# A change to a kernel

A Trainium2 kernel in raw Bass. Each change is traced through the code before it is run; then its result is given, and at the end why.

## The inputs

From the reference program:

~~~python
D_MODEL = 1024
BATCH = 1
SEQ = 256
DEPTH = 2
N_MIXERS = 4
PLE_DIM = 256
EPS = 1e-6
DSA_PATTERNS = ((128, 1), (512, 4), (2048, 16))
DSA_GROUPS = len(DSA_PATTERNS)
DSA_HEADS = 8
DSA_HEAD_DIM = D_MODEL // DSA_HEADS
DSA_IN = DSA_GROUPS * 3 * DSA_HEADS * DSA_HEAD_DIM
MLA_HEADS = D_MODEL // 64
MLA_Q_LORA = D_MODEL // 4
MLA_KV_LORA = D_MODEL // 8
MLA_NOPE = 64
MLA_ROPE = 32
MLA_V = 64
MLA_IN = MLA_Q_LORA + MLA_KV_LORA + MLA_ROPE
MLA_THETA = 10000.0
Q_BLOCK = 128
RET_HEADS = D_MODEL // 256
RET_QK = 256
RET_V = 512
RET_IN = RET_HEADS * (2 * RET_QK + 2 * RET_V)
RET_CHUNK = 128
RET_THETA = 10000.0
SSD_D_INNER = 2 * D_MODEL
SSD_HEAD_DIM = 64
SSD_HEADS = SSD_D_INNER // SSD_HEAD_DIM
SSD_GROUPS = 4
SSD_HEADS_PER_GROUP = SSD_HEADS // SSD_GROUPS
SSD_STATE = 128
SSD_CONV = 4
SSD_CONV_DIM = SSD_D_INNER + 2 * SSD_GROUPS * SSD_STATE
SSD_IN = SSD_D_INNER + SSD_CONV_DIM + SSD_HEADS
SSD_CHUNK = 128
MOE_GROUPS = 4
MOE_EXPERTS_PER_GROUP = 8
~~~

The reference program's inputs, by name, type and shape:

~~~text
x: float32 [1, 256, 1024]
p: float32 [2, 1, 256, 256]
norm_mix: float32 [2, 1024]
norm_moe: float32 [2, 1024]
norm_ple: float32 [2, 1024]
norm_final: float32 [1024]
dsa_w_in: float32 [1024, 9216]
dsa_w_out: float32 [1024, 1024]
mla_w_in: float32 [1024, 416]
mla_q_norm: float32 [256]
mla_w_qb: float32 [256, 1536]
mla_kv_norm: float32 [128]
mla_w_kvb: float32 [128, 2048]
mla_w_out: float32 [1024, 1024]
ret_w_in: float32 [1024, 6144]
ret_gn_w: float32 [2048]
ret_w_out: float32 [2048, 1024]
ssd_w_in: float32 [1024, 5152]
ssd_conv_w: float32 [4, 3072]
ssd_conv_b: float32 [3072]
ssd_dt_bias: float32 [32]
ssd_A_log: float32 [32]
ssd_D: float32 [32]
ssd_norm_w: float32 [2048]
ssd_w_out: float32 [2048, 1024]
moe_w_group: float32 [2, 1024, 4]
moe_b_group: float32 [2, 4]
moe_w_expert: float32 [2, 1024, 32]
moe_b_expert: float32 [2, 32]
moe_w_gate: float32 [2, 32, 1024, 512]
moe_w_up: float32 [2, 32, 1024, 512]
moe_w_down: float32 [2, 32, 512, 1024]
ple_w: float32 [2, 256, 1024]
ple_w_gate: float32 [2, 1024, 1024]
~~~

## The kernel

This version passes the check below. Parts that the changes do not touch are left out, as marked.

~~~python
from contextlib import ExitStack
import numpy as np
import concourse.bass as bass
from concourse import mybir
F32 = mybir.dt.float32
F32R = mybir.dt.float32r
I32 = mybir.dt.int32
U32 = mybir.dt.uint32
ALU = mybir.AluOpType
ACT = mybir.ActivationFunctionType
AX = mybir.AxisListType
P = 128
T = 256
TC = T // P
D = 1024
KD = D // P
EPS = 1e-6
BIG = 1.0e30
GROUPS, HEADS, DH = 3, 8, 128
PATTERNS = ((128, 1), (512, 4), (2048, 16))
DSA_SCALE = DH ** -0.5
CLASSES = 4
# ... lines 23 to 26 left out
MH, NOPE, ROPE, MV = 16, 64, 32, 64
QK = NOPE + ROPE
QL, KVL = 256, 128
MLA_IN = QL + KVL + ROPE
MLA_SCALE = QK ** -0.5
HALF = ROPE // 2
# ... lines 33 to 41 left out
PLE = 256
# ... lines 43 to 59 left out
class Tiles:
    DSA_OUT = 0
    MOE = [DSA_OUT + 2, 0]
    PLE = [MOE[0] + 3 * NE, 0]
    MLA = PLE[0] + 2
# ... lines 65 to 84 left out
    def used(t):
        if t < Tiles.MOE[0]:
            return "mix_out", TC + 1 + t - Tiles.DSA_OUT
        if Tiles.MLA <= t < Tiles.MLA_OUT:
            return ("lat_ready", "q_ready", "mv_ready")[t - Tiles.MLA], TC
# ... lines 90 to 98 left out
C_SLOT = C_SLOPE + GROUPS * HEADS
C_EID = C_SLOT + NGRP
C_GID = C_EID + NE
# ... lines 102 to 108 stand in the diff
W_ROUTER = W_KVG + 1
W_END = W_ROUTER + 2 * KD
def shape_constants():
# ... lines 112 to 120 left out
    c[:, C_SLOPE:C_SLOPE + n] = (slopes / DSA_SCALE).reshape(GROUPS, HEADS).T.reshape(1, n)
# ... lines 122 to 124 left out
    inv = 10000.0 ** (-np.arange(HALF, dtype=np.float32) / HALF)
    ang = (np.arange(T, dtype=np.float32)[:, None] * inv.astype(np.float32)).reshape(TC, P, HALF).transpose(1, 0, 2)
    c[:, C_COS:C_COS + TC * HALF] = np.cos(ang).reshape(P, -1)
    c[:, C_SIN:C_SIN + TC * HALF] = np.sin(ang).reshape(P, -1)
    return c
def distance_table():
    token = CLASSES * (np.arange(T) % (T // CLASSES)) + np.arange(T) // (T // CLASSES)
    d = np.zeros((P, TC, 4 * P), np.float32)
    for c in range(TC):
        own = slice(c * P, (c + 1) * P)
        for g, (window, dil) in enumerate(PATTERNS):
# ... lines 136 to 147 left out
        self.base, self.before, self.per = it * per, self.n, per
# ... lines 149 to 151 left out
def build(nc, x, out, consts, distances, gains, routers, rows, p_t, dsa_w_in, dsa_w_out, mla_w_in, mla_w_qb,
          mla_w_kvb, mla_w_out, moe_w_gate, moe_w_up, moe_w_down, ple_w, ple_w_gate):
    ctx = ExitStack()
    with ctx:
# ... lines 156 to 158 left out
        def S(name):
            if name not in sems:
                sems[name] = ctx.enter_context(nc.semaphore(name))
            return sems[name]
# ... lines 163 to 168 left out
        x_sb = sb("x_sb", [P, TC, D])
        hs, hs_at = sb_at("hs", [P, TC, KD, P])
        hT, hT_at = sb_at("hT", [P, KD, T])
        cst = sb("cst", [P, C_END])
        wts = sb("wts", [P, W_END])
        small = sb("small", [P, 256])
# ... lines 175 to 178 left out
        ps = ctx.enter_context(nc.psum_tensor("ps", [P, 8, 512], F32))
        ident = cst[:, C_ID:C_ID + P]
        def part(ap, at, *dims):
            n = 1
            for d in dims:
                n *= d
            v = ap[:, at:at + n]
            if len(dims) == 2:
                v = v.rearrange("p (a b) -> p a b", b=dims[1])
            elif len(dims) == 3:
                v = v.rearrange("p (a b c) -> p a b c", b=dims[1], c=dims[2])
            return v
        def scratch(at, *dims):
            return part(scr, at, *dims)
        def tile(t, k, n, at=0):
            return ring[:, Tiles.slot(t), :][:, at:at + k * n].rearrange("p (k n) -> p k n", n=n)
        landed = [S(f"landed_{s}") for s in range(RING)]
        landed_dsa = [S(f"landed_dsa_{s}") for s in range(2 * DTILES)]
        def wait_tile(eng, t, more=0):
            eng.wait_ge(landed[Tiles.slot(t)], 16 * (Tiles.fills(t) + more))
# ... lines 199 to 209 left out
        w_qk = [[part(ring_flat, qk_at(par, g), KD, 2 * DH) for g in range(GROUPS)] for par in range(2)]
        w_v = [part(ring_flat, v_at(par), KD, GROUPS * DH) for par in range(2)]
# ... lines 212 to 227 left out
        m_lat = scratch(11264, TC, MLA_IN)
        m_kr = scratch(12096, TC, QK)
        hs_flat = hs[:, :, :, :].rearrange("p c k t -> p (c k t)")
        m_qlT = part(hs_flat, 0, QL // P, T)
# ... lines 232 to 237 stand in the diff
        e_xT = [scratch(2304, KD, P), scratch(3328, KD, P)]
        e_wide = scratch(0, KD, 512)
        e_wide_d = scratch(0, FF // P, D)
        e_y = scratch(4352, D)
# ... lines 242 to 255 left out
        p_w = scratch(9224, TC, D)
        g_hi = [one_pass(f"g_hi_{n}", scr_at, 4096 * n, KD, 512) for n in range(2)]
        g_lo = [[one_pass(f"g_lo_{l}_{n}", ring_at, SLOT * Tiles.slot(Tiles.PLE[l] + n), KD, 512) for n in range(2)]
                for l in range(2)]
# ... lines 260 to 265 stand in the diff
        f_gain = scratch(11272, D)
        ss = part(small, 0, TC, 2)
        rstd = small[:, 134:136]
# ... lines 269 to 276 stand in the diff
        gp8 = part(small, 40, TC, 8)
        gm8 = part(small, 56, TC, 8)
        ev8 = part(small, 72, TC, 8)
        ngm = small[:, 88:90]
        gsum = small[:, 90:92]
        eg4 = small[:, 92:96]
        gif = small[:, 96:98]
        ef = part(small, 98, TC, 2)
        dif = small[:, 102:104]
        rr = part(small, 104, TC, 2)
        fits = part(small, 108, TC, 2)
        wgt = part(small, 112, TC, 2)
        wov = part(small, 116, TC, 2)
        slot_of = part(small, 120, TC, 2)
        cmax = small[:, 124:125]
        w_in = part(small, 128, TC, 2)
        den1 = small[:, 132:134]
        ones = small[:, 136:137]
        m_t = [[m_rope_k[:, 4 * c + n, :] for n in range(4)] for c in range(TC)]
        gi8 = part(small_u, 0, TC, 8)
        ei8 = part(small_u, 16, TC, 8)
        def bank(b, *dims):
            v = ps[:, b, :]
            return v if not dims else part(v, 0, *dims)
        junk_pd, junk_pa = [bank(4 + 2 * c) for c in range(TC)], [bank(5 + 2 * c) for c in range(TC)]
# ... lines 302 to 315 left out
        def _(sp):
# ... lines 317 to 320 left out
            def load(t, src, k, n):
                wait_free(t)
                sp.dma_start(tile(t, k, n), src).then_inc(landed[Tiles.slot(t)], 16)
# ... lines 324 to 338 left out
            for c in range(TC):
                sp.dma_start(x_sb[:, c, :], x[0, c * P:(c + 1) * P, :]).then_inc(S(f"x_in_{c}"), 16)
# ... lines 341 to 360 left out
            def load_experts(l):
# ... lines 362 to 364 left out
                sp.dma_start(x_sb[:, :, :], ple_w[l].rearrange("(k p) n -> p k n", p=P)).then_inc(S("p_in"), 16)
# ... lines 366 to 370 left out
            def load_ple(l):
                for n in range(2):
                    load(Tiles.PLE[l] + n, ple_gate_v[l][n], KD, 512)
# ... lines 374 to 386 left out
                            sp.dma_start(e_wide_d if j == 2 else e_wide, expert_weights(l, e, j) if j == 2 else
                                         wide.rearrange("e (k p) n -> p (e k) n", p=P)
                                         ).then_inc(S(f"o_landed{l}"), 16)
# ... lines 390 to 396 stand in the diff
                load(Tiles.MLA_OUT + n, mla_out_v[n], KD, 512)
            load_experts(1)
            load_overflow(1)
            load_ple(1)
            for c in range(TC):
                for n in range(2):
                    sp.wait_ge(S("final_d" if n else "final_a"), c + 1)
                    sp.dma_start(out[0, c * P:(c + 1) * P, 512 * n:512 * n + 512], x_sb[:, c, 512 * n:512 * n + 512]
# ... lines 405 to 407 left out
        def _(pool):
            pool.dma_start(wts[:, :], gains).then_inc(S("wts_in"), 16)
# ... lines 410 to 415 left out
            for l in range(2):
# ... lines 417 to 421 left out
                pool.tensor_tensor(r_w, r_w, part(wts, W_ROUTER + KD * l, KD).unsqueeze(2).to_broadcast([P, KD, NR]),
# ... lines 423 to 427 left out
                if l == 1:
                    pool.dma_start(f_gain, rows[0:1, 2 * NR:2 * NR + D].partition_broadcast(P)
# ... lines 430 to 434 left out
        def wait_x(eng, i, c, n):
            if i == 0:
                eng.wait_ge(S(f"x_in_{c}"), 16)
            else:
                at = 2 * c + n if i in (1, 4) else 2 * n + c
                eng.wait_ge(S("x_added"), 4 * {1: 0, 3: 1, 4: 2, 6: 3}[i] + at + 1)
        @block.scalar
        def _(act):
            def table(func):
                at = next(spare)
                act.activation(small[0:1, at:at + 1], ones[0:1, :], func)
            def square(i, c):
                wait_x(act, i, c, 1)
                act.activation((junk_a if i in (0, 1, 4) else junk_pa)[c], x_sb[:, c, 512:D], ACT.Square, accum_out=ss[:, c, 1:2]).then_inc(S("sq_a"), 1)
            def scale(i, c):
                act.activation(hs[:, c, 4:8, :], x_sb[:, c, :].rearrange("p (t k) -> p k t", k=KD)[:, 4:8, :],
                               ACT.Copy, scale=rstd[:, c:c + 1]).then_inc(S("hs_a"), 1)
            def norm_chunk(i, c):
                square(i, c)
                act.wait_ge(S("var_ready"), TC * i + c + 1)
                act.activation(root[:, c:c + 1], root[:, c:c + 1], ACT.Sqrt, scale=1.0 / D).then_inc(S("root_ready"), 1)
# ... lines 456 to 468 stand in the diff
                n = GROUPS * h + g
                alone = 16 if (par, g) == (0, 0) else 0
                act.wait_ge(landed_dsa[DTILES * par + g], dsa_fills(h, par, 2) - alone)
                if not first:
                    act.wait_ge(S("qk_ready"), n - 1)
                act.copy(w_qk_hi[(GROUPS * par + g) % 2], w_qk[par][g]).then_inc(S("w_qk_high"), 1)
            def high_v(h, par, first=False):
# ... lines 476 to 478 left out
                act.copy(w_v_hi, w_v[par]).then_inc(S("w_v_high"), 1)
            def copy_qk(h, g, buf, first=False):
# ... lines 481 to 483 left out
                act.copy(a_qk[buf][:, g, :], bank(proj_bank(buf, g))).then_inc(S("qk_copied"), 1)
            def attend(h):
                act.wait_ge(S("nmx_ready"), h + 1)
                for c in range(TC):
                    act.activation(a_s[:, c, :], a_s[:, c, :], ACT.Exp, bias=a_nmx[:, c:c + 1], scale=DSA_SCALE,
                                   accum_out=a_den[:, c:c + 1]).then_inc(S("e_ready"), 1)
            def copy_pT(h):
                act.wait_ge(S("pT_ready"), TC * h + 1)
                act.copy(a_pT[:, 0:4, :], bank(5, 4, P)).then_inc(S("pT_copied_a"), 1)
            def copy_o(h):
                act.wait_ge(S("o_ready"), h + 1)
                act.copy(a_o[:, bass.ds(h, 1), :].rearrange("p h (i r) -> p (h i) r", r=CLASSES),
                         in_order(bank(7)[:, 0:T])).then_inc(S("o_copied"), 1)
            def step(h_att, h_proj, buf, first=False, last=False):
# ... lines 498 to 505 left out
                else:
                    act.wait_ge(S("v_ready"), TC * (HEADS - 1))
                    for n in range(2):
                        wait_tile(act, Tiles.DSA_OUT + n)
                        act.copy(w_out_hi[n], tile(Tiles.DSA_OUT + n, KD, 512)).then_inc(S("w_out_high"), 1)
# ... lines 511 to 514 left out
                if last:
                    act.wait_ge(S("o_copied"), HEADS - 1)
                    act.copy(a_o_hi[:, 0:HEADS - 1, :], a_o[:, 0:HEADS - 1, :]).then_inc(S("o_high"), 1)
# ... lines 518 to 523 left out
            act.wait_ge(S("hT_ready"), 2)
            high_hT(0, 0)
            act.wait_ge(S("first_q_in"), 16)
            act.copy(w_qk_hi[0][:, :, 0:DH], w_qk[0][0][:, :, 0:DH]).then_inc(S("first_q_high"), 1)
            act.wait_ge(S("hT_turned"), 4)
            high_hT(0, 1).then_inc(S("hT_high"), 1)
            act.wait_ge(S("hT_ready"), 4)
# ... lines 531 to 533 left out
            act.copy(w_qk_hi[0][:, :, DH:2 * DH], w_qk[0][0][:, :, DH:2 * DH]).then_inc(S("w_qk_high"), 1)
# ... lines 535 to 553 left out
            def experts(l):
                for c in range(TC):
                    act.wait_ge(S("ngm_ready"), 2 * l + c + 1)
                    act.activation(eg4, r_lg[:, c, 0:NG], ACT.Exp, bias=ngm[:, c:c + 1],
                                   accum_out=gsum[:, c:c + 1]).then_inc(S("gsum_ready"), 1)
# ... lines 559 to 562 left out
                with act.Fori(0, ITERS) as it:
                    for i in range(BODY):
# ... lines 565 to 575 left out
                        if i == GE:
                            act.wait_ge(S("pw_ready"), ITERS * l + it + 1)
                            act.copy(p_w[:, :, bass.ds(T * it, T)], bank(7, TC, T)).then_inc(S("pw_copied"), 1)
                act.wait_ge(S("flag_ready"), l + 1)
                count = act.value_load(flag[0:1, l:l + 1], min_val=0, max_val=T)
                with act.If(count > CAP):
                    with act.Fori(0, NE) as e:
                        for c in range(TC):
                            act.wait_ge(S(f"o_gate{l}"), TC * e + c + 1)
                            act.activation(o_sil[:, c, :], bank(4 + c), ACT.Silu,
                                           scale=rstd[:, c:c + 1]).then_inc(S(f"o_silu{l}"), 1)
                    act.wait_ge(S(f"o_down{l}"), NE + 1)
            def final(c):
                act.wait_ge(S("x_gained"), c + 1)
                act.wait_ge(S("rstd_ready"), 6 * TC + c + 1)
                act.activation(x_sb[:, c, 0:512], p_w[:, c, 0:512], ACT.Copy, scale=rstd[:, c:c + 1]
                               ).then_inc(S("final_a"), 1)
            def ple(l):
                i = 3 * l + 2
                gain = part(wts, W_GAIN + i * KD, KD)
                def high_gate(n, ks):
                    t = Tiles.PLE[l] + n
                    wait_tile(act, t)
                    for k in ks:
                        act.activation(g_hi[n][:, k, :], tile(t, KD, 512)[:, k, :], ACT.Copy,
                                       scale=gain[:, k:k + 1]).then_inc(S("g_high"), 1)
                def take_x(c):
                    act.wait_ge(S("scattered" if c else "scattered_0"), (NGRP + c) * (l + 1))
                    act.copy(x_sb[:, c, 512:D], bank(2 * c + 1)).then_inc(S("y_taken_a"), 1)
                def sigmoid(c, n):
                    act.wait_ge(S("pg_ready"), GATES * l + 2 * n + c + 1)
                    act.activation(p_sig[:, c, 512 * n:512 * n + 512], bank(2 * c + n), ACT.Sigmoid,
                                   scale=rstd[:, c:c + 1]).then_inc(S("sig_ready"), 1)
# ... lines 609 to 611 left out
                for c in range(TC):
                    for b in range(2):
                        act.wait_ge(S("hT_turned"), 4 * i + 2 * c + b + 1)
                        act.copy(hT_hi[:, c, 4 * b:4 * b + 4, :], bank(4 + 2 * c + b, 4, P)).then_inc(S("hT_high"), 1)
                high_gate(0, range(EARLY, KD))
                high_gate(1, range(KD))
                table(ACT.Sqrt)
                act.wait_ge(S("var_ready"), TC * i + TC)
# ... lines 620 to 648 stand in the diff
            experts(0)
            ple(0)
            for c in range(TC):
                act.wait_ge(S("lat_ready"), c + 1)
# ... lines 653 to 660 stand in the diff
            act.wait_ge(S("q_ready"), 2)
            act.copy(m_q[:, 1, :], ps[:, 0:3, :].rearrange("p a b -> p (a b)")).then_inc(S("q_copied_a"), 1)
            for j in range(MH // 2):
                act.wait_ge(S("k_ready"), j + 1)
                act.copy(m_kT[0:NOPE, 2 * j, :], bank(3 + 4 * (j % 2))[0:NOPE, 0:T]).then_inc(S("k_copied"), 1)
            def m_exps(j):
                act.wait_ge(S("m_nmx"), j + 1)
                for h2 in range(2):
                    for c, (a, b) in enumerate(((0, P), (P, 3 * P))):
                        ins = act.activation(m_s[j % 3][:, h2, a:b], m_s[j % 3][:, h2, a:b], ACT.Exp,
                                             bias=m_nmx[j % 3][:, c, h2:h2 + 1], scale=MLA_SCALE,
                                             accum_out=m_den[j % 3][:, c, h2:h2 + 1])
                ins.then_inc(S("m_exp"), 1)
            def m_copy_o(j):
                act.wait_ge(S("m_o_ready"), j + 1)
                act.copy(m_o[:, j, :], bank(4)[:, 0:T]).then_inc(S("m_o_copied"), 1)
            table(ACT.Exp)
            for j in range(1, MH // 2, 2):
                act.wait_ge(S("qT_ready"), j + 1)
                act.copy(m_qT[0:QK, 2 * j:2 * j + 2, :], bank(7, 2, T)[0:QK, :, :]).then_inc(S("qT_copied_a"), 1)
                if j in (5, 7):
                    m_exps((j - 5) // 2)
            for j in range(MH // 2):
                act.wait_ge(S("m_pT_ready"), j + 1)
                act.copy(m_pT[j % 2][:, 1, :], bank(3)[:, 0:384]).then_inc(S("m_pT_copied_a"), 1)
# ... lines 686 to 690 left out
            table(ACT.Sqrt)
# ... lines 692 to 694 left out
            ple(1)
        @block.vector
        def _(dve):
            link = Link(dve, S("dve_link"))
            def square(i, c):
                wait_x(dve, i, c, 0)
                dve.tensor_tensor_reduce(out=(junk_d if i in (0, 1, 4) else junk_pd)[c], in0=x_sb[:, c, 0:512], in1=x_sb[:, c, 0:512], scale=1.0,
                                         scalar=0.0, op0=ALU.mult, op1=ALU.add,
# ... lines 703 to 709 stand in the diff
            def unroot(i, a, b):
                dve.wait_ge(S("root_ready"), TC * i + b)
                dve.reciprocal(rstd[:, a:b], root[:, a:b]).then_inc(S("rstd_ready"), b - a)
                dve.wait_ge(S("rstd_ready"), TC * i + b)
            def scale(i, c):
                dve.tensor_scalar(hs[:, c, 0:4, :], x_sb[:, c, :].rearrange("p (t k) -> p k t", k=KD)[:, 0:4, :],
                                  rstd[:, c:c + 1], None, ALU.mult).then_inc(S("hs_d"), 1)
            def gains_on(i, c):
                if i == 0:
                    dve.wait_ge(S("wts_in"), 16)
                gain = part(wts, W_GAIN + i * KD, KD)
                for b in range(2):
                    dve.wait_ge(S("hT_turned"), 4 * i + 2 * c + b + 1)
                    if i == 0:
                        for k in range(4 * b, 4 * b + 4):
                            ins = dve.tensor_scalar(by_class(hT[:, k:k + 1, :], c)[:, 0, :, :],
                                                    bank(4 + 2 * c + b, 4, P)[:, k % 4, :].rearrange(
                                                        "p (i r) -> p r i", r=CLASSES), gain[:, k:k + 1], None, ALU.mult)
                        ins.then_inc(S("hT_ready"), 1)
                    else:
# ... lines 730 to 737 stand in the diff
                dve.tensor_tensor(w_qk_lo[par][g], w_qk[par][g],
                                  w_qk_hi[(GROUPS * par + g) % 2].bitcast(F32), ALU.subtract).then_inc(S("w_qk_low"), 1)
            def low_v(h, par):
# ... lines 741 to 750 left out
            def softmax_head(h):
                dve.wait_ge(S("s_ready"), h + 1)
                for g in range(GROUPS):
                    slope = cst[:, bass.ds(C_SLOPE + GROUPS * h + g, 1)]
                    cols = slice(SEEN_AT[g], SEEN_AT[g] + SEEN[g])
                    for c in range(TC):
                        ins = dve.scalar_tensor_tensor(out=a_s[:, c, cols], in0=a_dist[:, c, cols], scalar=slope,
                                                       in1=bank(2 + c)[:, cols], op0=ALU.mult, op1=ALU.add)
                ins.then_inc(S("s_taken"), 1)
                dve.wait_ge(S("s_taken"), h + 1)
                link(dve.tensor_reduce(a_mx, a_s, AX.X, ALU.max))
                dve.tensor_scalar(a_nmx, a_mx, -DSA_SCALE, None, ALU.mult).then_inc(S("nmx_ready"), 1)
            def softmax_tail(h):
                dve.wait_ge(S("e_ready"), 2 * h + 2)
                link(dve.reciprocal(a_den, a_den))
# ... lines 766 to 810 left out
            with dve.Fori(0, HEADS // 2 - 2) as it:
                link.enter(it, 4)
                step(2 * it + 1, 2 * it + 2, 0)
                step(2 * it + 2, 2 * it + 3, 1)
            link.leave(HEADS // 2 - 2)
            step(HEADS - 3, HEADS - 2, 0)
            step(HEADS - 2, HEADS - 1, 1, last=True)
# ... lines 818 to 821 left out
            last = a_o_hi[:, HEADS - 1, :].bitcast(F32).rearrange("p (i r) -> p i r", r=CLASSES)
            dve.tensor_tensor(a_o_lo[:, HEADS - 1, :].rearrange("p (i r) -> p i r", r=CLASSES), in_order(bank(7)[:, 0:T]),
                              last, ALU.subtract).then_inc(S("o_low"), 1)
            def add_mixed(l):
                def add(c, n):
                    dve.wait_ge(S("mix_out"), 4 * l + 2 * c + n + 1)
                    x_half = x_sb[:, c, 512 * n:512 * n + 512]
                    dve.tensor_tensor(x_half, x_half, bank(mix_bank(l, c, n)), ALU.add).then_inc(S("x_added"), 1)
                return add
# ... lines 831 to 837 stand in the diff
                if c == 0:
                    dve.wait_ge(S("bias_in"), 16)
                    dve.wait_ge(S("fills"), 2)
# ... lines 841 to 843 left out
                dve.scalar_tensor_tensor(out=r_lg[:, c, :], in0=lg, scalar=root_of, in1=bias, op0=ALU.mult, op1=ALU.add)
                link(dve.scalar_tensor_tensor(out=gp8[:, c, 0:NG], in0=lg[:, 0:NG], scalar=root_of, in1=bias[:, 0:NG],
                                              op0=ALU.mult, op1=ALU.add))
                link(dve.max(gm8[:, c, :], gp8[:, c, :]))
                dve.tensor_scalar(ngm[:, c:c + 1], gm8[:, c, 0:1], -1.0, None, ALU.mult).then_inc(S("ngm_ready"), 1)
                link(dve.max_index(gi8[:, c, :], gm8[:, c, :], gp8[:, c, :]))
                link(dve.tensor_copy(gif[:, c:c + 1], gi8[:, c, 0:1]))
                link(dve.tensor_scalar(r_em[:, c, :], cst[:, C_GID:C_GID + NE], gif[:, c:c + 1], BIG,
                                       ALU.is_equal, ALU.mult))
                link(dve.scalar_tensor_tensor(out=r_em[:, c, :], in0=r_em[:, c, :], scalar=-BIG,
                                              in1=r_lg[:, c, NG:NR], op0=ALU.add, op1=ALU.add))
                link(dve.max(ev8[:, c, :], r_em[:, c, :]))
                link(dve.max_index(ei8[:, c, :], ev8[:, c, :], r_em[:, c, :]))
                link(dve.tensor_copy(ef[:, c, :], ei8[:, c, 0:2]))
                for a, m in enumerate((r_m0, r_m1)):
                    ins = dve.tensor_scalar(m[:, c, :], cst[:, C_EID:C_EID + NE], ef[:, c, a:a + 1], None, ALU.is_equal)
                link(ins)
                dve.tensor_tensor(r_m[:, c, :], r_m0[:, c, :], r_m1[:, c, :], ALU.add).then_inc(S("choice_ready"), 1)
            def one_hot(c, grp):
                slots = e_iota[:, bass.ds(P * grp, P)]
                link(dve.tensor_scalar(e_oneh[:, c, :], slots, slot_of[:, c, 0:1], None, ALU.is_equal))
# ... lines 865 to 882 left out
            def weigh_choices(l):
# ... lines 884 to 887 left out
                link(dve.tensor_tensor(w_in[:, :, 1], w_in[:, :, 0], dif, ALU.mult))
                link(dve.tensor_tensor(wgt, w_in, fits, ALU.mult))
                link(dve.tensor_tensor(wov, w_in, wgt, ALU.subtract))
            def spilled(l):
                dve.wait_ge(S("counts_ready"), l + 1)
                link(dve.tensor_reduce(cmax[0:1, :], bank(7)[0:1, 0:NE], AX.X, ALU.max))
                dve.tensor_copy(flag[0:1, l:l + 1], cmax[0:1, :]).then_inc(S("flag_ready"), 1)
                for c in range(TC):
                    link(dve.tensor_scalar(r_wo[:, c, :], r_m0[:, c, :], wov[:, c, 0:1], None, ALU.mult))
                    link(dve.scalar_tensor_tensor(out=r_wo[:, c, :], in0=r_m1[:, c, :], scalar=wov[:, c, 1:2],
                                                  in1=r_wo[:, c, :], op0=ALU.mult, op1=ALU.add))
            def overflow_rows(l):
# ... lines 900 to 903 left out
                gain = part(wts, W_ROUTER + KD * l, KD)
                dve.tensor_tensor(hT[:, :, :], hT[:, :, :], gain.unsqueeze(2).to_broadcast([P, KD, T]), ALU.mult).then_inc(S(f"o_x{l}"), 1)
            def take_gathered(l, grp, half, buf, src=bank(7, 4, P)):
                gain = part(wts, W_GAIN + (3 * l + 1) * KD, KD)
# ... lines 908 to 911 left out
            def experts(l):
                i, add = 3 * l + 1, add_mixed(l)
                add(0, 0)
                add(0, 1)
# ... lines 916 to 927 stand in the diff
                choose(l, 1)
                dve.tensor_tensor(dif, ev8[:, :, 1], ev8[:, :, 0], ALU.subtract).then_inc(S("dif_ready"), 1)
                place(l, 1)
# ... lines 931 to 934 left out
                with dve.Fori(0, ITERS) as it:
                    link.enter(it, BODY + (1 + TC) * BODY // GE)
                    for i in range(BODY):
# ... lines 938 to 941 left out
                        link(dve.tensor_tensor(e_h.rearrange("p (j m) -> p m j", j=FF // P),
# ... lines 943 to 960 left out
                        if i % GE == 2:
# ... lines 962 to 967 left out
                            dve.tensor_tensor(e_wt[0], e_wt[0], e_wt[1], ALU.add).then_inc(S("wt_ready"), 1)
# ... lines 969 to 982 left out
            def add_ple(l):
                def add(c, n):
# ... lines 985 to 990 left out
                    dve.tensor_tensor(x_half, x_half, g, ALU.add).then_inc(S("x_added"), 1)
                return add
            def ple(l, finish):
# ... lines 994 to 1001 left out
                def take_x(c):
                    dve.wait_ge(S("scattered" if c else "scattered_0"), (NGRP + c) * (l + 1))
                    dve.tensor_copy(x_sb[:, c, 0:512], bank(2 * c)).then_inc(S("y_taken_d"), 1)
# ... lines 1005 to 1013 left out
                for c in range(TC):
                    dve.wait_ge(S("y_taken_a"), TC * l + c + 1)
                    dve.wait_ge(S("hT_low"), TC + 2 * TC * l + 2 * c + 2)
                    dve.tensor_tensor_reduce(out=ps[:, 4 + 2 * c:6 + 2 * c, :].rearrange("p a b -> p (a b)"),
                                             in0=x_sb[:, c, :], in1=x_sb[:, c, :], scale=1.0, scalar=0.0, op0=ALU.mult,
                                             op1=ALU.add, accum_out=ss[:, c, 0:1]).then_inc(S("sq_d"), 1)
                dve.wait_ge(S("sq_d"), TC * i + TC)
                dve.tensor_scalar(root, ss[:, :, 0], EPS * D, None, ALU.add).then_inc(S("var_ready"), TC)
                unroot(i, 0, TC)
                low_gate(1, range(KD))
                add, i = add_ple(l), 3 * l + 3
                for c in range(TC):
                    add(c, 0)
# ... lines 1027 to 1042 stand in the diff
                cols = slice(512 + PART * h, 512 + PART * h + PART)
                dve.wait_ge(S("sig_ready"), GATES * l + 4 + h)
                g, x_part = p_sig[:, 1, cols], x_sb[:, 1, cols]
                link(dve.tensor_tensor(g, g, p_w[:, 1, cols], ALU.mult))
                return dve.tensor_tensor(x_part, x_part, g, ALU.add)
            def final_gain(c):
# ... lines 1049 to 1073 stand in the diff
                dve.tensor_tensor(t[0], k1, cc, ALU.mult)
                dve.tensor_tensor(t[1], k2, sn, ALU.mult)
                dve.tensor_tensor(t[2], k1, sn, ALU.mult)
                link(dve.tensor_tensor(t[3], k2, cc, ALU.mult))
                dve.tensor_tensor(kr[:, NOPE:NOPE + HALF], t[0], t[1], ALU.subtract)
                dve.tensor_tensor(kr[:, NOPE + HALF:QK], t[2], t[3], ALU.add).then_inc(S("kr_ready"), 1)
# ... lines 1080 to 1088 left out
            dve.wait_ge(S("q_ready"), 1)
            dve.tensor_copy(m_q[:, 0, :], ps[:, 4:7, :].rearrange("p a b -> p (a b)")).then_inc(S("q_copied_d"), 1)
            dve.wait_ge(S("q_copied_d"), 1)
            for c in range(TC):
# ... lines 1093 to 1099 left out
                q1, q2 = qh[:, :, NOPE:NOPE + HALF], qh[:, :, NOPE + HALF:QK]
                cb = cos[:, c, :].unsqueeze(1).to_broadcast([P, MH, HALF])
# ... lines 1102 to 1108 left out
                dve.tensor_tensor(q2, t[2], t[3], ALU.add).then_inc(S("q_rot"), 1)
# ... lines 1110 to 1115 left out
            def m_scores(j):
                dve.wait_ge(S("m_s_ready"), j + 1)
                dve.tensor_tensor(m_s[j % 3], ps[:, 5:7, 0:384], causal, ALU.add).then_inc(S("s_taken"), 1)
# ... lines 1119 to 1146 left out
            def finish_last(c):
                if c == 0:
                    wait_x(dve, 6, 0, 1)
                last = x_sb[:, c, 512:D]
# ... lines 1151 to 1154 left out
        def _(pe):
            def turn_rows(i, c):
                if i == 0 and c == 0:
                    pe.wait_ge(S("ident_in"), 16)
                for b in range(2):
                    pe.wait_ge(S("hs_a" if b else "hs_d"), TC * SCALED[i] + c + 1)
                    for k in range(4):
                        mm = pe.transpose(bank(4 + 2 * c + b)[:, k * P:(k + 1) * P], hs[:, c, 4 * b + k, :], ident)
                    mm.then_inc(S("hT_turned"), 1)
            def turn_x(i, c):
                for b in range(2):
                    for k in range(4):
                        mm = pe.transpose(bank(4 + 2 * c + b)[:, k * P:(k + 1) * P],
                                          x_sb[:, c, (4 * b + k) * P:(4 * b + k + 1) * P], ident)
                    mm.then_inc(S("hT_turned"), 1)
# ... lines 1170 to 1239 left out
            for w, h in ((w_qk_hi[0], hT_hi), (w_qk_hi[0], hT_lo), (w_qk_lo[0][0], hT_hi)):
# ... lines 1241 to 1244 left out
                for which in range(2):
                    if w is w_qk_hi[0] and h is hT_hi and which == 1:
                        pe.wait_ge(S("w_qk_high"), 1)
                    for k in range(KD):
                        first = w is w_qk_hi[0] and h is hT_hi and which == 0 and k == 0
                        last = w is not w_qk_hi[0] and k == KD - 1
# ... lines 1251 to 1262 left out
            def mix_part(l, c, n, ks, last=True):
# ... lines 1264 to 1271 left out
                if last:
# ... lines 1273 to 1277 left out
            for n in range(2):
                mix_part(0, 0, n, range(KD - 1), last=False)
            turn(HEADS - 1)
            mix_part(0, 1, 0, range(BESIDE), last=False)
# ... lines 1282 to 1294 left out
                return mm
            def experts(l):
                i = 3 * l + 1
# ... lines 1298 to 1305 stand in the diff
                                       start=(k == 0), stop=(k == KD - 1))
                    mm.then_inc(S("logits_ready"), 1)
                def count(dst, terms):
                    for n, (w, d) in enumerate(terms):
# ... lines 1310 to 1314 left out
                def seed(c, n):
                    return pe.matmul(bank(2 * c + n), ident, x_sb[:, c, 512 * n:512 * n + 512], start=True, stop=True)
                def turn_added(c):
                    pe.wait_ge(S("x_added"), 8 * l + 2 * c + 2)
                    turn_x(i, c)
                def scaled(c):
                    pe.wait_ge(S("hs_d"), TC * SCALED[i] + c + 1)
                    pe.wait_ge(S("hs_a"), TC * SCALED[i] + c + 1)
# ... lines 1323 to 1326 left out
                if l == 0:
                    mix_part(l, 1, 1, range(BESIDE), last=False)
                logits(0)
                mix_part(l, 1, 1, range(BESIDE, KD - 1), last=False)
# ... lines 1331 to 1434 left out
            def ple(l):
# ... lines 1436 to 1463 left out
                def high_by_low(c, n):
                    for k in range(KD):
                        if c == 0:
                            pe.wait_ge(S("g_low"), 2 * KD * l + KD * n + k + 1)
                        mm = gate(c, n, k, hT_hi, g_lo[l][n], last=(k == KD - 1))
# ... lines 1469 to 1483 left out
                for k in range(KD):
                    gate(0, 1, k, hT_lo, g_hi[1])
# ... lines 1486 to 1492 stand in the diff
            def turn_latents(c):
                cols = slice(c * P, (c + 1) * P)
                pe.wait_ge(S("ln_ready"), 2 * c + 2)
                for k in range(QL // P):
                    pe.transpose(bank(2, 2, T)[:, k, cols], m_lat[:, c, k * P:(k + 1) * P], ident)
# ... lines 1498 to 1526 stand in the diff
            for j in range(MH // 2):
                if j >= 2:
# ... lines 1529 to 1616 left out
            ple(1)
def kernel(**inputs):
# ... lines 1619 to 1621 left out
    gains = [a[n][l] for l in range(2) for n in ("norm_mix", "norm_moe", "norm_ple")]
    routers = [np.concatenate([a["moe_w_group"][l], a["moe_w_expert"][l]], axis=1) for l in range(2)]
    arrays = {
        "x": a["x"],
# ... lines 1626 to 1632 stand in the diff
        "rows": np.concatenate([a["moe_b_group"][0], a["moe_b_expert"][0], a["moe_b_group"][1],
                                a["moe_b_expert"][1], a["norm_final"]]).reshape(1, -1),
        "p_t": np.ascontiguousarray(a["p"][:, 0].transpose(0, 2, 1)),
    }
    for n in ("dsa_w_in", "dsa_w_out", "mla_w_in", "mla_w_qb", "mla_w_kvb", "mla_w_out", "moe_w_gate", "moe_w_up",
# ... lines 1638 to 1646 left out
~~~

## The check

Each version is built for the chip and then run in the instruction-level simulator with its race detector on. The run must end, and the outputs must be finite and agree with the reference within bounds. A version can fail by a data race, a semaphore race, a deadlock, NaN or inf, wrong values, a read of memory that it has not written, or a refusal by the build. The simulator fills memory that was never written with NaN and refuses most reads of bytes that still belong to an earlier tile. The race detector takes semaphore waits and drains, with what follows from them, as order. Queue order serves between TensorE's matmuls and transposes, except in the row-tile case below; on another engine it does not order a compute instruction's write after an earlier compute instruction's read, whatever the distance. It also counts as data races, when nothing orders them, two engines on one PSUM bank and 32-partition quadrant, reads included; two matmuls from different row tiles of one tiling mode into one bank and quadrant; and two Pool instructions in which different Q7 cores both read or both write the same 16 partitions, the cores being counted from each operand's start partition. A wait on an engine's compute instruction covers its earlier compute instructions. Most reads of SBUF or PSUM bytes last written under another tensor's name are refused, padding included.

## Change 1, to the kernel above

~~~diff
--- before.py
+++ after.py
@@ -102,7 +102,8 @@
 C_COS = C_GID + NE
 C_SIN = C_COS + TC * HALF
 C_END = C_SIN + TC * HALF
-SCALED = {0: 0, 1: 1, 3: 2, 4: 3, 6: 4}
+SQUARED = {0: 0, 1: 1, 3: 2, 4: 3, 6: 4}
+SCALED = {0: 0, 1: 1, 4: 2}
 W_GAIN = 0
 W_QG = 6 * KD
 W_KVG = W_QG + QL // P
@@ -232,6 +233,7 @@
         m_kvT = hs_flat[:, 512:512 + T]
         m_s = [part(hs_flat, 0, 2, 384), part(hs_flat, 768, 2, 384), scratch(11776, 2, 384)]
         m_rope_k = scratch(12288, 8, HALF)
+        m_kx = scratch(12416, TC, ROPE)
         m_rope = [scratch(11264 + T * j, MH, HALF) for j in range(4)]
         m_v = hT[:, :, :].rearrange("p k t -> p (k t)").rearrange("p (c n) -> p c n", c=TC)
         e_oneh = scratch(0, TC, P)
@@ -260,6 +262,7 @@
         o_sil = scratch(4352, TC, 512)
         o_hT = scratch(5376, 4, P)
         p_sig = scratch(0, TC, D)
+        p_junk = [scratch(2048 + 1024 * c, 2, 512) for c in range(TC)]
         r_w = scratch(12544, KD, NR)
         r_b = scratch(12544 + KD * NR, 2 * NR)
         junk_d, junk_a = [scratch(1024 * c, 512) for c in range(TC)], [scratch(1024 * c + 512, 512) for c in range(TC)]
@@ -269,8 +272,9 @@
         root = small[:, 138:140]
         spare = iter(range(140, 200))
         a_mx, a_nmx, a_den = small[:, 4:6], small[:, 6:8], small[:, 8:10]
-        m_ss = part(small, 12, TC, 2)
-        m_rs = part(small, 16, TC, 2)
+        m_ss = part(small, 224, TC, 3)
+        m_rs = part(small, 230, TC, 3)
+        m_eps = small[:, 236:238]
         m_mx = part(small, 20, 2, 2)
         m_nmx = [part(small, 200 + 4 * j, 2, 2) for j in range(3)]
         m_den = [part(small, 212 + 4 * j, 2, 2) for j in range(3)]
@@ -390,7 +394,7 @@
             load_experts(0)
             load_overflow(0)
             load_ple(0)
-            load(Tiles.MLA, mla_w_in.rearrange("(p k) n -> p k n", k=KD), KD, MLA_IN)
+            load(Tiles.MLA, mla_w_in.rearrange("(k p) n -> p k n", p=P), KD, MLA_IN)
             load(Tiles.MLA + 1, mla_w_qb.rearrange("(k p) n -> p k n", p=P), QL // P, MH * QK)
             load(Tiles.MLA + 2, mla_w_kvb.rearrange("(k p) n -> p k n", p=P), 1, MH * (NOPE + MV))
             for n in range(2):
@@ -456,13 +460,15 @@
                 if i < 6:
                     act.wait_ge(S("rstd_ready"), TC * i + c + 1)
                     scale(i, c)
+            def take_turned(u, c):
+                act.wait_ge(S("hT_turned"), 4 * (1, 3, 4)[u] + 2 * c + 2)
+                act.copy(hT[:, 4:8, c * P:(c + 1) * P], bank(5 + 2 * c, 4, P)).then_inc(S("xT_copied_a"), 1)
             def norm_aside(l, c):
                 i = 3 * l + 1
                 square(i, c)
                 act.wait_ge(S("var_ready"), TC * i + c + 1)
                 act.activation(root[:, c:c + 1], root[:, c:c + 1], ACT.Sqrt, scale=1.0 / D).then_inc(S("root_ready"), 1)
-                act.wait_ge(S("hT_turned"), 4 * i + 2 * c + 2)
-                act.copy(hT[:, 4:8, c * P:(c + 1) * P], bank(5 + 2 * c, 4, P)).then_inc(S("xT_copied_a"), 1)
+                take_turned(2 * l, c)
                 act.wait_ge(S("rstd_ready"), TC * i + c + 1)
                 scale(i, c)
             def high_qk(h, g, par, first=False):
@@ -620,29 +626,48 @@
                 act.activation(root, root, ACT.Sqrt, scale=1.0 / D).then_inc(S("root_ready"), TC)
                 table(ACT.Sigmoid)
                 act.wait_ge(S("rstd_ready"), TC * i + TC)
-                for c, n in ((0, 0), (1, 0), (0, 1)):
-                    sigmoid(c, n)
+                sigmoid(0, 0)
+                sigmoid(1, 0)
+                if l == 0:
+                    wait_tile(act, Tiles.MLA)
+                    in_gain = part(wts, W_GAIN + 3 * KD, KD)
+                    for k in range(KD):
+                        w_k = tile(Tiles.MLA, KD, MLA_IN)[:, k, :]
+                        act.activation(w_k, w_k, ACT.Copy, scale=in_gain[:, k:k + 1]).then_inc(S("w_in_ready"), 1)
+                sigmoid(0, 1)
                 i = 3 * l + 3
                 for c in range(TC):
                     wait_x(act, i, c, 0)
-                    act.activation(junk_pd[c], x_sb[:, c, 0:512], ACT.Square, accum_out=ss[:, c, 0:1]).then_inc(S("sq_d"), 1)
-                table(ACT.Sqrt)
-                norm_chunk(i, 0)
-                table(ACT.Sigmoid)
-                for h in range(2):
+                    act.activation(p_junk[c][:, 0, :], x_sb[:, c, 0:512], ACT.Square, accum_out=ss[:, c, 0:1]
+                                   ).then_inc(S("sq_d"), 1)
+                def square_last():
+                    wait_x(act, i, 0, 1)
+                    act.activation(p_junk[0][:, 1, :], x_sb[:, 0, 512:D], ACT.Square, accum_out=ss[:, 0, 1:2]
+                                   ).then_inc(S("sq_a"), 1)
+                def sigmoid_part(h):
                     act.wait_ge(S("pg_ready"), GATES * l + 4 + h)
                     act.activation(p_sig[:, 1, 512 + PART * h:512 + PART * h + PART], bank(3 - h)[:, 0:PART], ACT.Sigmoid,
                                    scale=rstd[:, 1:2]).then_inc(S("sig_ready"), 1)
+                if l == 0:
+                    sigmoid_part(0)
+                    take_turned(1, 0)
+                    square_last()
+                    sigmoid_part(1)
+                    table(ACT.Sqrt)
+                    take_turned(1, 1)
+                    return
                 table(ACT.Sqrt)
-                if l == 1:
-                    final(0)
+                square_last()
+                act.wait_ge(S("var_ready"), TC * i + 1)
+                act.activation(root[:, 0:1], root[:, 0:1], ACT.Sqrt, scale=1.0 / D).then_inc(S("root_ready"), 1)
+                table(ACT.Sigmoid)
+                for h in range(2):
+                    sigmoid_part(h)
+                table(ACT.Sqrt)
+                final(0)
                 act.wait_ge(S("var_ready"), TC * i + 2)
                 act.activation(root[:, 1:2], root[:, 1:2], ACT.Sqrt, scale=1.0 / D).then_inc(S("root_ready"), 1)
-                if l == 0:
-                    act.wait_ge(S("rstd_ready"), TC * i + 2)
-                    scale(i, 1)
-                else:
-                    final(1)
+                final(1)
             table(ACT.Sqrt)
             for c in range(TC):
                 norm_aside(0, c)
@@ -653,8 +678,8 @@
                 for j, (a, b) in enumerate(((0, QL), (QL, QL + KVL))):
                     ins = act.activation(p_w[:, c, a:b], bank(c)[:, a:b], ACT.Square, accum_out=m_ss[:, c, j:j + 1])
                 ins.then_inc(S("lat_sq"), 1)
-                act.wait_ge(S("lat_var"), c + 1)
-                act.activation(m_rs[:, c, :], m_ss[:, c, :], ACT.Sqrt).then_inc(S("lat_root"), 1)
+                act.wait_ge(S("var_ready"), TC * 3 + c + 1)
+                act.activation(m_rs[:, c, :], m_ss[:, c, :], ACT.Sqrt).then_inc(S("root_ready"), 1)
             act.wait_ge(S("lnT_copied"), 4)
             act.copy(m_kT[NOPE:QK, :, :], bank(3)[NOPE:QK, T:2 * T].unsqueeze(1).to_broadcast([ROPE, MH, T])
                      ).then_inc(S("kr_spread"), 1)
@@ -703,7 +728,7 @@
                                          accum_out=ss[:, c, 0:1]).then_inc(S("sq_d"), 1)
             def roots(i, a, b):
                 dve.wait_ge(S("sq_d"), TC * i + b)
-                dve.wait_ge(S("sq_a"), TC * SCALED[i] + b)
+                dve.wait_ge(S("sq_a"), TC * SQUARED[i] + b)
                 dve.scalar_tensor_tensor(out=root[:, a:b], in0=ss[:, a:b, 0], scalar=EPS * D, in1=ss[:, a:b, 1],
                                          op0=ALU.add, op1=ALU.add).then_inc(S("var_ready"), b - a)
                 unroot(i, a, b)
@@ -730,8 +755,8 @@
                         dve.tensor_tensor(hT[:, 4 * b:4 * b + 4, c * P:(c + 1) * P], bank(4 + 2 * c + b, 4, P),
                                           gain[:, 4 * b:4 * b + 4].unsqueeze(2).to_broadcast([P, 4, P]),
                                           ALU.mult).then_inc(S("hT_ready"), 1)
-            def take_turned(l, c):
-                dve.wait_ge(S("hT_turned"), 4 * (3 * l + 1) + 2 * c + 1)
+            def take_turned(u, c):
+                dve.wait_ge(S("hT_turned"), 4 * (1, 3, 4)[u] + 2 * c + 1)
                 dve.tensor_copy(hT[:, 0:4, c * P:(c + 1) * P], bank(4 + 2 * c, 4, P)).then_inc(S("xT_copied_d"), 1)
             def low_qk(h, g, par):
                 dve.wait_ge(S("w_qk_high"), GROUPS * h + g + 1)
@@ -831,7 +856,7 @@
             def variance(i, c):
                 square(i, c)
                 dve.wait_ge(S("sq_d"), TC * i + c + 1)
-                dve.wait_ge(S("sq_a"), TC * SCALED[i] + c + 1)
+                dve.wait_ge(S("sq_a"), TC * SQUARED[i] + c + 1)
                 dve.scalar_tensor_tensor(out=root[:, c:c + 1], in0=ss[:, c:c + 1, 0], scalar=EPS * D,
                                          in1=ss[:, c:c + 1, 1], op0=ALU.add, op1=ALU.add).then_inc(S("var_ready"), 1)
             def choose(l, c):
@@ -916,12 +941,12 @@
                 variance(i, 0)
                 unroot(i, 0, 1)
                 scale(i, 0)
-                take_turned(l, 0)
+                take_turned(2 * l, 0)
                 add(1, 0)
                 choose(l, 0)
                 add(1, 1)
                 variance(i, 1)
-                take_turned(l, 1)
+                take_turned(2 * l, 1)
                 unroot(i, 1, 2)
                 scale(i, 1)
                 place(l, 0)
@@ -1027,16 +1052,20 @@
                 add(0, 1)
                 if l == 1:
                     final_gain(0)
-                roots(i, 0, 1)
-                finish(0)
-                if l == 1:
+                    roots(i, 0, 1)
+                    finish(0)
                     final_gain(1)
+                else:
+                    take_turned(1, 0)
                 link(add_part(l, 0))
                 add_part(l, 1).then_inc(S("x_added"), 1)
                 wait_x(dve, i, 1, 1)
                 last = x_sb[:, 1, 512:D]
-                dve.tensor_tensor_reduce(out=junk_pa[1], in0=last, in1=last, scale=1.0, scalar=0.0,
+                dve.tensor_tensor_reduce(out=p_junk[1][:, 1, :], in0=last, in1=last, scale=1.0, scalar=0.0,
                                          op0=ALU.mult, op1=ALU.add, accum_out=ss[:, 1, 1:2]).then_inc(S("sq_a"), 1)
+                if l == 0:
+                    take_turned(1, 1)
+                    return
                 roots(i, 1, 2)
                 finish(1)
             def add_part(l, h):
@@ -1049,25 +1078,30 @@
                 if c == 0:
                     dve.wait_ge(S("f_gain_in"), 16)
                 dve.tensor_tensor(p_w[:, c, 0:512], x_sb[:, c, 0:512], f_gain[:, 0:512], ALU.mult).then_inc(S("x_gained"), 1)
-            def finish_first(c):
-                scale(3, c)
-                gains_on(3, c)
             experts(0)
-            ple(0, finish_first)
+            ple(0, None)
             cos = part(cst, C_COS, TC, HALF)
             sin = part(cst, C_SIN, TC, HALF)
             qg, kvg = part(wts, W_QG, QL // P), wts[:, W_KVG:W_KVG + 1]
             def lat_norm(c):
+                dve.wait_ge(S("sq_d"), TC * 3 + c + 1)
+                dve.wait_ge(S("sq_a"), TC * SQUARED[3] + c + 1)
+                link(dve.scalar_tensor_tensor(out=m_eps[:, c:c + 1], in0=ss[:, c, 0:1], scalar=EPS * D, in1=ss[:, c, 1:2],
+                                              op0=ALU.add, op1=ALU.add))
+                dve.tensor_scalar(m_ss[:, c, 2:3], m_eps[:, c:c + 1], 1.0 / D, None, ALU.mult)
+                link(dve.tensor_scalar(m_eps[:, c:c + 1], m_eps[:, c:c + 1], EPS / D, None, ALU.mult))
                 dve.wait_ge(S("lat_sq"), c + 1)
-                link(dve.tensor_scalar(m_ss[:, c, 0:1], m_ss[:, c, 0:1], 1.0 / QL, EPS, ALU.mult, ALU.add))
-                dve.tensor_scalar(m_ss[:, c, 1:2], m_ss[:, c, 1:2], 1.0 / KVL, EPS, ALU.mult,
-                                  ALU.add).then_inc(S("lat_var"), 1)
-                dve.wait_ge(S("lat_root"), c + 1)
-                link(dve.reciprocal(m_rs[:, c, :], m_rs[:, c, :]))
+                link(dve.tensor_scalar(m_ss[:, c, 0:1], m_ss[:, c, 0:1], 1.0 / QL, m_eps[:, c:c + 1], ALU.mult, ALU.add))
+                dve.tensor_scalar(m_ss[:, c, 1:2], m_ss[:, c, 1:2], 1.0 / KVL, m_eps[:, c:c + 1], ALU.mult,
+                                  ALU.add).then_inc(S("var_ready"), 1)
+                dve.wait_ge(S("root_ready"), TC * 3 + c + 1)
+                dve.reciprocal(m_rs[:, c, :], m_rs[:, c, :]).then_inc(S("rstd_ready"), 1)
+                dve.wait_ge(S("rstd_ready"), TC * 3 + c + 1)
                 for j, (a, b) in enumerate(((0, QL), (QL, QL + KVL))):
                     dve.tensor_scalar(m_lat[:, c, a:b], bank(c)[:, a:b], m_rs[:, c, j:j + 1], None,
                                       ALU.mult).then_inc(S("ln_ready"), 1)
-                k1, k2 = bank(c)[:, QL + KVL:QL + KVL + HALF], bank(c)[:, QL + KVL + HALF:MLA_IN]
+                link(dve.tensor_scalar(m_kx[:, c, :], bank(c)[:, QL + KVL:MLA_IN], m_rs[:, c, 2:3], None, ALU.mult))
+                k1, k2 = m_kx[:, c, 0:HALF], m_kx[:, c, HALF:ROPE]
                 t, kr = m_t[c], m_kr[:, c, :]
                 cc, sn = cos[:, c, :], sin[:, c, :]
                 dve.memset(kr[:, 0:NOPE], 0.0)
@@ -1298,8 +1332,8 @@
                 low = cst[:, C_LOW:C_LOW + P]
                 all_ones = ones.to_broadcast([P, P])
                 def logits(c):
-                    pe.wait_ge(S("xT_copied_d"), TC * l + c + 1)
-                    pe.wait_ge(S("xT_copied_a"), TC * l + c + 1)
+                    pe.wait_ge(S("xT_copied_d"), 2 * TC * l + c + 1)
+                    pe.wait_ge(S("xT_copied_a"), 2 * TC * l + c + 1)
                     pe.wait_ge(S("router_ready"), l + 1)
                     for k in range(KD):
                         mm = pe.matmul(bank(4)[:, c * NR:(c + 1) * NR], hT[:, k, c * P:(c + 1) * P], r_w[:, k, :],
@@ -1486,7 +1520,8 @@
                 high_by_low(0, 1)
                 gate_part(0)
                 if l == 0:
-                    turn_rows(3, 0)
+                    wait_x(pe, 3, 0, 1)
+                    turn_x(3, 0)
                 gate_part(1)
             experts(0)
             ple(0)
@@ -1498,29 +1533,39 @@
                 pe.transpose(bank(3)[:, cols], m_lat[:, c, QL:QL + KVL], ident)
                 pe.wait_ge(S("kr_ready"), c + 1)
                 pe.transpose(bank(3)[0:QK, T + c * P:T + (c + 1) * P], m_kr[:, c, :], ident).then_inc(S("lnT"), 1)
-            def project_q(c):
+            def project_q(c, ns):
                 pe.wait_ge(S("lnT_copied"), 2 * c + 2)
                 b = 4 if c == 0 else 0
-                for n in range(3):
+                for n in ns:
                     for k in range(QL // P):
                         mm = pe.matmul(bank(b + n), m_qlT[:, k, c * P:(c + 1) * P],
                                        tile(Tiles.MLA + 1, QL // P, MH * QK)[:, k, 512 * n:512 * n + 512],
                                        start=(k == 0), stop=(k == QL // P - 1))
-                mm.then_inc(S("q_ready"), 1)
-            wait_tile(pe, Tiles.MLA)
-            for c in range(TC):
-                if c == 1:
-                    turn_rows(3, 1)
-                pe.wait_ge(S("hT_ready"), 4 + 2 * c + 2)
-                for k in range(KD):
+                if 2 in ns:
+                    mm.then_inc(S("q_ready"), 1)
+            def latents(c, ks):
+                if 0 in ks:
+                    pe.wait_ge(S("xT_copied_d"), TC + c + 1)
+                    pe.wait_ge(S("xT_copied_a"), TC + c + 1)
+                    pe.wait_ge(S("w_in_ready"), KD)
+                for k in ks:
                     mm = pe.matmul(bank(c)[:, 0:MLA_IN], hT[:, k, c * P:(c + 1) * P],
                                    tile(Tiles.MLA, KD, MLA_IN)[:, k, :], start=(k == 0), stop=(k == KD - 1))
-                mm.then_inc(S("lat_ready"), 1)
+                if KD - 1 in ks:
+                    mm.then_inc(S("lat_ready"), 1)
+            wait_tile(pe, Tiles.MLA)
+            latents(0, range(4))
+            wait_x(pe, 3, 1, 1)
+            turn_x(3, 1)
+            latents(0, range(4, KD))
+            latents(1, range(5))
             turn_latents(0)
+            latents(1, range(5, KD))
             wait_tile(pe, Tiles.MLA + 1)
-            project_q(0)
+            project_q(0, range(2))
             turn_latents(1)
-            project_q(1)
+            project_q(0, range(2, 3))
+            project_q(1, range(3))
             pe.wait_ge(S("kr_spread"), 1)
             wait_tile(pe, Tiles.MLA + 2)
             kvb = tile(Tiles.MLA + 2, MH, NOPE + MV)
@@ -1626,7 +1671,7 @@
         "consts": shape_constants(),
         "distances": distance_table(),
         "gains": np.ascontiguousarray(np.concatenate(
-            [g.reshape(KD, P).T if n % 3 == 2 else g.reshape(P, KD) for n, g in enumerate(gains)]
+            [g.reshape(KD, P).T if n % 3 == 2 or n == 3 else g.reshape(P, KD) for n, g in enumerate(gains)]
             + [a["mla_q_norm"].reshape(-1, P).T, a["mla_kv_norm"].reshape(-1, P).T]
             + [a["norm_moe"][l].reshape(KD, P).T for l in range(2)], axis=1)),
         "routers": np.stack([r.reshape(KD, P, NR).transpose(1, 0, 2).reshape(P, KD * NR) for r in routers]),
~~~

### Trace

1. The diff in order.
- `SQUARED` keeps the old table for `sq_a`. `SCALED` drops i=3 and i=6.
- `m_kx` is new at scratch 12416, 64 words. `p_junk` is new at scratch 2048 to 4096.
- `m_ss` and `m_rs` grow to three columns at small 224 and 230. `m_eps` is new at 236:238.
- SP loads MLA weights as `(k p)`.
- ACT: `take_turned(u, c)` fills hT[4:8]. The MLA weight is scaled in place by the gain (`w_in_ready`). Squares go to `p_junk`. The l=0 tail returns early. The latent root now uses `var_ready` and `root_ready`.
- DVE: `take_turned(u, c)`, an early return for l=0, and a new `lat_norm` with `m_eps`, a third root column and `m_kx`.
- PE: logits wait counts double, `turn_x(3, c)` replaces `turn_rows`, `latents` is split, and `project_q` takes a list.
- Host: gain n == 3 takes the `(k p)` layout.

2. Does the mathematics hold? hT now holds raw x, and the weight carries the gain, so the latent is L = normalised / r. The normalised result is L / sqrt(mean(L²) + EPS/r²), with 1/r² = (ss + EPS·D)/D. The code sets `m_eps` = ss0 + EPS·D + ss1, then multiplies by EPS/D, which is EPS/r². Column 2 is `m_eps`/D = 1/r², and its root's reciprocal is r, applied to the rope part through `m_kx`. Values agree. The layout agrees too: `turn_x` puts column k·128+p on partition p, matching the `(k p)` weight and `g.reshape(KD, P).T` for n == 3.

3. Space in `small`: `m_den` ends at 212+8+4 = 224, `m_ss` is 224:230, `m_rs` 230:236, `m_eps` 236:238, within 256. `spare` stops before 200. No overlap.

4. Scratch: `m_rope_k` ends at 12288+128 = 12416, where `m_kx` begins; it ends at 12480, below `r_w` at 12544. `m_s[2]` covers 11776 to 12544, but DVE writes it in `m_scores`, after the linked rope reads of `m_kx`. `m_kx` is written in full (32 columns per c) before it is read.

5. Can `p_junk` overwrite `g_hi[0]` (scratch 0 to 4096) while PE reads it? ACT first passes `sigmoid(0, 0)` and `sigmoid(1, 0)`, which wait on the gates of both chunks for n=0. The first `p_junk` write follows on that queue, so the users of `g_hi[0]` are done. Nothing reads `p_junk`.

6. Counts on `hT_turned`: `turn_x(3, 0)` raises 12 to 14 and `turn_x(3, 1)` to 16. DVE waits for 13 then 15, ACT for 14 then 16. `xT_copied_*` values are 1,2 for u=0, 3,4 for u=1 and 5,6 for u=2; latents wait `TC + c + 1` = 3, 4, and logits for l=1 wait 5, 6. They match.

7. Is there a cycle at the PLE tail? PE waits x_added ≥ 7, met by DVE's `add(0, 1)`. `gate_part(0)` is already issued, so `sigmoid_part(0)` proceeds, then `take_turned(1, 0)`. `gate_part(1)` follows the transposes. DVE's `add_part(l, 1)` raises x_added to 8, which frees `turn_x(3, 1)`. Before that PE needs xT counts of 3 and w_in_ready 8. No cycle appears.

8. Could `sq_a` ≥ 5 be met by DVE's c=1 square instead of ACT's `square_last`? DVE's square comes after `add_part(l, 1)`, which waits for `sigmoid_part(1)`'s `sig_ready`. On ACT that is behind `square_last`, and a wait on an ACT instruction covers its earlier ones. The increments are ordered.

9. Banks: latents(0) writes bank 0 after `xT_copied_a` 3, behind `sigmoid(0, 0)` on ACT; bank 1's `sigmoid(0, 1)` is behind the same wait. `turn_latents(0)` works in banks 2 and 3 while the group in bank 1 is open. Opening a group clears written-bits only in its own bank, as the Trainium skill's PSUM page states, so bank 1's sum survives. Bank 2 was last read by `sigmoid_part(1)`, covered by x_added 8. `project_q(0, ...)` uses banks 4 to 6, whose copies preceded the latents of chunk 1.

10. Now `lat_norm`, c=0:
`link(dve.scalar_tensor_tensor(out=m_eps[:, c:c + 1], ...))` writes small column 236, and the link orders the next reader.
`dve.tensor_scalar(m_ss[:, c, 2:3], m_eps[:, c:c + 1], 1.0 / D, None, ALU.mult)` reads column 236. It has neither link nor increment.
`link(dve.tensor_scalar(m_eps[:, c:c + 1], m_eps[:, c:c + 1], EPS / D, ...))` writes column 236.
Does anything stand between that read and that write? The link around the third instruction increments on its completion and waits afterwards, so it orders later users only. The link on the first precedes both. Nothing else is printed between them.

11. Does VectorE queue order suffice? The check says that outside TensorE queue order does not order a write after an earlier read, whatever the distance. The same four bytes per partition are read by the second instruction and written by the third. This is an unordered write after read. Link's body is left out, but its use after each producer elsewhere, such as `link(dve.reciprocal(a_den, a_den))`, shows a link orders what follows it. The pair recurs for c=1 on column 237.

12. The rest of `lat_norm`: column 2 of `m_ss` reaches ACT's root through the later DVE `var_ready` increment, which covers it. The reciprocal is followed by a wait on `rstd_ready` 7 then 8. The `m_kx` write is linked before the rope products. The final `kr` writes are behind the link on `t[3]`.

13. The in-place weight scale is ACT reading and writing the same bytes in one instruction; PE waits w_in_ready 8 before the first matmul. The tile is waited for through `wait_tile`. Closed.

14. Weighing: counts, aliases, banks and mathematics hold in the printed lines. The fault is the unlinked read of `m_eps` followed by its in-place rewrite, present on every schedule in layer 1's latent norm. Values would probably still be right, so the forecast is that the race detector reports a data race on `m_eps`, with no earlier failure seen.

Verdict before the run: it fails with a data race (chance of passing: 8 in 100).

### Result

The version passed the check. It also gave the right result on a Trainium2 chip.

## Why change 1 passed

A near version failed with a data race:

~~~text
PsumBankConflict: PSUM bank conflict (core 0): DVE READ(ps) and the earlier PE WRITE(ps) both use PSUM bank 4, partitions 0-31, and nothing orders them: the earlier instruction is PE instruction #5037 and engine DVE is only synchronized with PE instructions through #5032.
Prior Instruction I-5759 :  PE Matmult wait:S[router_ready]>=2 out=[dt.float32@ps_set+2048:[[4096, 128], [1, 36]]] in=[dt.float32@scr_set+12544:[[13056, 128], [1, 36]], dt.float32@hT_set:[[2048, 128], [1, 128]]] start_tensor_calc=True stop_tensor_calc=False tile_size=(128, 128) tile_position=(0, 0) 
[cut]
~~~

From that version to this one:

~~~diff
--- before.py
+++ after.py
@@ -1333,6 +1333,6 @@
                 all_ones = ones.to_broadcast([P, P])
                 def logits(c):
-                    pe.wait_ge(S("xT_copied_d"), TC * l + c + 1)
-                    pe.wait_ge(S("xT_copied_a"), TC * l + c + 1)
+                    pe.wait_ge(S("xT_copied_d"), 2 * TC * l + c + 1)
+                    pe.wait_ge(S("xT_copied_a"), 2 * TC * l + c + 1)
                     pe.wait_ge(S("router_ready"), l + 1)
                     for k in range(KD):
~~~

The easiest break is the count on `xT_copied_d` and `xT_copied_a`. `take_turned(1, c)` now also raises them between the two MoE layers, so they already stand at 4 when layer 1's experts begin. `logits(c)` must wait for `2 * TC * l + c + 1`, that is 5 and 6.

The near version kept `TC * l + c + 1`, that is 3 and 4, already met by the MLA transposes' copies. PE could then write logits into `bank(4)[:, c * NR:(c + 1) * NR]` while DVE's `take_turned(2 * l, c)` had still to read `bank(4 + 2 * c, 4, P)`, which is the same bank 4 for c=0 (for c=1 it is bank 6).

The message fits. The matmul waits `S[router_ready]>=2`, so l=1, and it writes at `ps_set+2048`, which is bank 4 column 0, so c=0. DVE is the reader. That the read is `take_turned(2, 0)` is likely, since the message does not name it.

The deciding rule is the check's: two engines on one PSUM bank and quadrant need an order. The message applies it, and the Trainium skill's PSUM page makes such a collision a hardware error.

Why the unlinked `m_eps` pair passes is not settled by the printed lines.

The trace in hindsight. Step 6 was right: 5 and 6 are the needed counts. The forecast drawn from steps 10 and 11 went wrong. They took `dve.tensor_scalar(m_ss[:, c, 2:3], m_eps[:, c:c + 1], 1.0 / D, None, ALU.mult)` and the linked rewrite of `m_eps` as an unordered pair, and step 11 stated it without reserve. What `link` adds after its instruction was inferred from uses such as `link(dve.reciprocal(a_den, a_den))`. The run reported no race there, so step 14's forecast did not hold.

The VectorE page says that the next op does not start until the pipe empties, but also that a next op that is not held starts earlier, and that this makes no read-after-write safe; the pair here is a write after a read. Step 11 left that page unused for the chip side, though it does not state the checker's view.

The counts in steps 6, 7, 8 and 12 recount correctly.

To carry over. When a helper that increments a semaphore gains a call between two existing uses, recompute every later wait on that semaphore; an unchanged threshold is then met early, and a PSUM bank still being read can be overwritten.
